# Earlier start and new pacing of the MLA half of the output projection (`fill_out`), between the last attention units and the GLA heads

A Trainium2 kernel in Tile, reviewed for correctness before it was run.

## The reference

~~~python
import jax, jax.numpy as jnp
from jax import lax
import numpy as np
D_MODEL = 2048
BATCH = 1
SEQ = 512
DEPTH = 1
MLA_HEADS = 8
MLA_Q_RANK = 512
MLA_KV_RANK = 256
MLA_NOPE_DIM = 128
MLA_ROPE_DIM = 64
MLA_QK_DIM = MLA_NOPE_DIM + MLA_ROPE_DIM
MLA_V_DIM = 128
MLA_WIDTH = MLA_HEADS * MLA_V_DIM
ROPE_THETA = 10000.0
Q_BLOCK = 128
NEG_INF = -1e30
GLA_HEADS = 4
GLA_VALUE_DIM = D_MODEL // 2
GLA_KEY_DIM = GLA_VALUE_DIM // 2
GLA_HEAD_K = GLA_KEY_DIM // GLA_HEADS
GLA_HEAD_V = GLA_VALUE_DIM // GLA_HEADS
GLA_GATE_RANK = 16
GLA_GATE_TAU = 16.0
GLA_CHUNK = 64
MIX_WIDTH = MLA_WIDTH + GLA_VALUE_DIM
IN_SPLITS = (MLA_Q_RANK, MLA_KV_RANK, MLA_ROPE_DIM,
             GLA_KEY_DIM, GLA_KEY_DIM, GLA_VALUE_DIM, GLA_GATE_RANK, GLA_VALUE_DIM)
IN_COLS = sum(IN_SPLITS)
D_FF = -(-8 * D_MODEL // (3 * 256)) * 256
N_MOD = 6
RMS_EPS = 1e-6
kernel_name = "hybrid_mla_gla_sandwich_adaln_block"
def rms_norm(x, w, eps=RMS_EPS):
    xf = x.astype(jnp.float32)
    y = xf * lax.rsqrt(jnp.mean(xf * xf, axis=-1, keepdims=True) + eps)
    return (y * w.astype(jnp.float32)).astype(x.dtype)
def split_cols(z, sizes):
    out, start = [], 0
    for s in sizes:
        out.append(z[..., start:start + s])
        start += s
    return out
def rope_cos_sin(positions, dim):
    inv_freq = 1.0 / (ROPE_THETA ** (jnp.arange(0, dim, 2, dtype=jnp.float32) / dim))
    ang = positions.astype(jnp.float32)[..., None] * inv_freq
    return jnp.cos(ang), jnp.sin(ang)
def apply_rope(x, cos, sin):
    half = x.shape[-1] // 2
    x1 = x[..., :half].astype(jnp.float32)
    x2 = x[..., half:].astype(jnp.float32)
    out = jnp.concatenate([x1 * cos - x2 * sin, x2 * cos + x1 * sin], axis=-1)
    return out.astype(x.dtype)
def mla_mixer(c_q, c_kv, k_rope, positions, g_q, w_uq, g_kv, w_uk, w_uv):
    B, S, _ = c_q.shape
    H = MLA_HEADS
    q = (rms_norm(c_q, g_q) @ w_uq).reshape(B, S, H, MLA_QK_DIM)
    c_kv = rms_norm(c_kv, g_kv)
    k_nope = (c_kv @ w_uk).reshape(B, S, H, MLA_NOPE_DIM)
    v = (c_kv @ w_uv).reshape(B, S, H, MLA_V_DIM)
    cos, sin = rope_cos_sin(positions, MLA_ROPE_DIM)
    q_rope = apply_rope(q[..., MLA_NOPE_DIM:], cos[:, :, None, :], sin[:, :, None, :])
    k_rope = apply_rope(k_rope, cos, sin)
    q = jnp.concatenate([q[..., :MLA_NOPE_DIM], q_rope], axis=-1) * (MLA_QK_DIM ** -0.5)
    k = jnp.concatenate(
        [k_nope, jnp.broadcast_to(k_rope[:, :, None, :], (B, S, H, MLA_ROPE_DIM))], axis=-1)
    q = q.transpose(0, 2, 1, 3)
    k = k.transpose(0, 2, 1, 3)
    v = v.transpose(0, 2, 1, 3)
    nb = S // Q_BLOCK
    q_blocks = q.reshape(B, H, nb, Q_BLOCK, MLA_QK_DIM).transpose(2, 0, 1, 3, 4)
    k_pos = jnp.arange(S)
    def attend(args):
        q_blk, blk = args
        q_pos = blk * Q_BLOCK + jnp.arange(Q_BLOCK)
        s = jnp.einsum('bhqd,bhkd->bhqk', q_blk, k).astype(jnp.float32)
        s = jnp.where(k_pos[None, :] <= q_pos[:, None], s, NEG_INF)
        p = jax.nn.softmax(s, axis=-1).astype(v.dtype)
        return jnp.einsum('bhqk,bhkd->bhqd', p, v)
    o = lax.map(attend, (q_blocks, jnp.arange(nb)))
    return o.transpose(1, 0, 3, 2, 4).reshape(B, S, MLA_WIDTH)
def gla_mixer(q, k, v, a_lr, r, w_gate_up, b_gate, g_gla):
    B, S, _ = q.shape
    H, dk, dv, C = GLA_HEADS, GLA_HEAD_K, GLA_HEAD_V, GLA_CHUNK
    N = S // C
    f32 = jnp.float32
    log_a = jax.nn.log_sigmoid((a_lr @ w_gate_up + b_gate).astype(f32)) / GLA_GATE_TAU
    def chunked(t, d):
        return t.reshape(B, N, C, H, d).transpose(0, 3, 1, 2, 4).astype(f32)
    qc = chunked(q, dk) * (dk ** -0.5)
    kc = chunked(k, dk)
    vc = chunked(v, dv)
    bc = jnp.cumsum(chunked(log_a, dk), axis=3)
    b_last = bc[:, :, :, -1:, :]
    q_dec = qc * jnp.exp(bc)
    k_inv = kc * jnp.exp(-bc)
    k_dec = kc * jnp.exp(b_last - bc)
    causal = jnp.tril(jnp.ones((C, C), dtype=bool))
    attn = jnp.einsum('bhncd,bhnjd->bhncj', q_dec, k_inv)
    attn = jnp.where(causal, attn, 0.0)
    o_intra = jnp.einsum('bhncj,bhnjv->bhncv', attn, vc)
    d_state = jnp.einsum('bhncd,bhncv->bhndv', k_dec, vc)
    decay = jnp.exp(b_last[:, :, :, 0, :])
    def step(state, inp):
        q_n, ds_n, decay_n = inp
        o_n = jnp.einsum('bhcd,bhdv->bhcv', q_n, state)
        state = decay_n[..., None] * state + ds_n
        return state, o_n
    init = jnp.zeros((B, H, dk, dv), f32)
    _, o_inter = lax.scan(step, init, (jnp.moveaxis(q_dec, 2, 0),
                                       jnp.moveaxis(d_state, 2, 0),
                                       jnp.moveaxis(decay, 2, 0)))
    o = o_intra + jnp.moveaxis(o_inter, 0, 2)
    o = o.transpose(0, 2, 3, 1, 4).reshape(B, S, H, dv)
    o = rms_norm(o, g_gla) * jax.nn.silu(r.reshape(B, S, H, dv).astype(f32))
    return o.reshape(B, S, GLA_VALUE_DIM).astype(q.dtype)
def setup_inputs(seed: int = 0) -> dict:
    key = jax.random.key(seed)
    ks = jax.random.split(key, 24)
    f32 = jnp.float32
    L = DEPTH
    def nrm(k, shape, scale):
        return jax.random.normal(k, shape, f32) * scale
    def gain(k, shape):
        return 1.0 + 0.02 * jax.random.normal(k, shape, f32)
    offsets = jax.random.randint(ks[2], (BATCH, 1), 0, 4096, dtype=jnp.int32)
    positions = offsets + jnp.arange(SEQ, dtype=jnp.int32)[None, :]
    return {
        'x': nrm(ks[0], (BATCH, SEQ, D_MODEL), 1.0),
        'c': nrm(ks[1], (BATCH, D_MODEL), 1.0),
        'positions': positions,
        'w_ada': nrm(ks[3], (L, D_MODEL, N_MOD * D_MODEL), D_MODEL ** -0.5),
        'b_ada': nrm(ks[4], (L, N_MOD * D_MODEL), 0.01),
        'g_pre_mix': gain(ks[5], (L, D_MODEL)),
        'g_post_mix': gain(ks[6], (L, D_MODEL)),
        'w_in': nrm(ks[7], (L, D_MODEL, IN_COLS), D_MODEL ** -0.5),
        'g_q': gain(ks[8], (L, MLA_Q_RANK)),
        'w_uq': nrm(ks[9], (L, MLA_Q_RANK, MLA_HEADS * MLA_QK_DIM), MLA_Q_RANK ** -0.5),
        'g_kv': gain(ks[10], (L, MLA_KV_RANK)),
        'w_uk': nrm(ks[11], (L, MLA_KV_RANK, MLA_HEADS * MLA_NOPE_DIM), MLA_KV_RANK ** -0.5),
        'w_uv': nrm(ks[12], (L, MLA_KV_RANK, MLA_HEADS * MLA_V_DIM), MLA_KV_RANK ** -0.5),
        'w_gate_up': nrm(ks[13], (L, GLA_GATE_RANK, GLA_KEY_DIM), GLA_GATE_RANK ** -0.5),
        'b_gate': nrm(ks[14], (L, GLA_KEY_DIM), 0.1),
        'g_gla': gain(ks[15], (L, GLA_HEAD_V)),
        'w_out': nrm(ks[16], (L, MIX_WIDTH, D_MODEL), MIX_WIDTH ** -0.5),
        'g_pre_ffn': gain(ks[17], (L, D_MODEL)),
        'g_post_ffn': gain(ks[18], (L, D_MODEL)),
        'w_ffn_gate': nrm(ks[19], (L, D_MODEL, D_FF), D_MODEL ** -0.5),
        'w_ffn_up': nrm(ks[20], (L, D_MODEL, D_FF), D_MODEL ** -0.5),
        'w_ffn_down': nrm(ks[21], (L, D_FF, D_MODEL), D_FF ** -0.5),
    }
def reference(x, c, positions, w_ada, b_ada, g_pre_mix, g_post_mix, w_in, g_q, w_uq,
              g_kv, w_uk, w_uv, w_gate_up, b_gate, g_gla, w_out, g_pre_ffn, g_post_ffn,
              w_ffn_gate, w_ffn_up, w_ffn_down):
    for l in range(DEPTH):
        ada = jax.nn.silu(c) @ w_ada[l] + b_ada[l]
        shift_m, scale_m, gate_m, shift_f, scale_f, gate_f = [
            t[:, None, :] for t in jnp.split(ada, N_MOD, axis=-1)]
        h = rms_norm(x, g_pre_mix[l]) * (1.0 + scale_m) + shift_m
        z = h @ w_in[l]
        c_q, c_kv, k_rope, q_g, k_g, v_g, a_g, r_g = split_cols(z, IN_SPLITS)
        o_mla = mla_mixer(c_q, c_kv, k_rope, positions, g_q[l], w_uq[l],
                          g_kv[l], w_uk[l], w_uv[l])
        o_gla = gla_mixer(q_g, k_g, v_g, a_g, r_g, w_gate_up[l], b_gate[l], g_gla[l])
        o = jnp.concatenate([o_mla, o_gla], axis=-1) @ w_out[l]
        x = x + gate_m * rms_norm(o, g_post_mix[l])
        h = rms_norm(x, g_pre_ffn[l]) * (1.0 + scale_f) + shift_f
        f = (jax.nn.silu(h @ w_ffn_gate[l]) * (h @ w_ffn_up[l])) @ w_ffn_down[l]
        x = x + gate_f * rms_norm(f, g_post_ffn[l])
    return x
_drawn_inputs = setup_inputs
def setup_inputs(seed=0):
    import zlib
    import numpy as np
    out = dict(_drawn_inputs(seed))
    spreads = {}
    factors = {'g_pre_mix': 3.062,
     'g_post_mix': 5.035,
     'g_q': 8.0,
     'g_kv': 8.0,
     'g_gla': 16.941,
     'g_pre_ffn': 13.057,
     'g_post_ffn': 21.781}
    for name, (base, spread) in spreads.items():
        noise = np.random.default_rng([zlib.crc32(name.encode()), seed]).standard_normal(out[name].shape)
        drawn = base * np.exp(spread * noise) if base else spread * noise
        out[name] = __import__('jax').numpy.asarray(drawn.astype(out[name].dtype))
    for name, factor in factors.items():
        out[name] = (out[name] * factor).astype(out[name].dtype)
    return out
~~~

## The kernel before

This version passed the check below.

Parts that the change does not touch are left out, as marked.

~~~python
import itertools
import math
from contextlib import ExitStack, contextmanager
import numpy as np
import concourse.bass as bass
import concourse.tile as tile
from concourse import mybir
from concourse._compat import with_exitstack
F32 = mybir.dt.float32
F32R = mybir.dt.float32r
I32 = mybir.dt.int32
AF = mybir.ActivationFunctionType
ALU = mybir.AluOpType
AX = mybir.AxisListType
PSUM = bass.MemoryType.PSUM
DRAM = bass.MemoryType.DRAM
P = 128
S = 512
D = 2048
KT = D // P
DFF = 5632
NT = S // P
EPS = 1e-6
MAGIC = 12582912.0
N_T2 = 73
NBLK = DFF // 256
PRO = 6
ATT_SCALE = 192.0 ** -0.5
GLA_SCALE = 128.0 ** -0.5
ORDER = [[(k, b) for k in range(4) for b in range(4)], [(k, b) for b in range(4) for k in range(4)]]
# ... lines 31 to 38 left out
C_BADA, C_GPRE, C_GPOST, C_GPREF, C_GPOSTF, C_GQ, C_GKV, C_GGLA = 0, 96, 112, 128, 144, 160, 164, 166
N_COLS = 168
K_ID, K_MASK, K_U, K_PQ, K_PD, K_DD, K_TRI, K_FREQ = 0, 128, 256, 384, 512, 640, 768, 896
N_CST = 897
# ... lines 43 to 62 left out
def block_kernel(ctx, tc, x, c, pos, w_ada, cols, w_g1, w_kqvr, w_uq, w_uk, w_uv, wg17,
# ... lines 64 to 66 left out
    cp = ep(tc.tile_pool(name="cp", bufs=1))
    sp = ep(tc.tile_pool(name="sp", bufs=N_T2))
    wp = ep(tc.tile_pool(name="wp", bufs=4))
    sm = ep(tc.tile_pool(name="sm", bufs=8))
    pp = ep(tc.tile_pool(name="pp", bufs=4, space=PSUM))
    dp = ep(tc.tile_pool(name="dp", bufs=1, space=DRAM))
    V, A, T = nc.vector, nc.scalar, nc.tensor
# ... lines 74 to 81 left out
    def in_order():
# ... lines 83 to 85 left out
        for i in nc.cur_bb.bb.instructions[n0:]:
            if i.engine == mybir.EngineType.PE:
                if prev is not None:
                    tc.add_manual_dep(i, prev.name, mybir.DependencyInfo(
                        mybir.DependencyClass.NoSync, mybir.DependencyReason.DATA), reason="in order")
                prev = i
    def t2(dt=F32, n=512):
        return sp.tile([P, n], dt, tag="t2k", name=nm("t"))
    def bank(g):
        return pp.tile([P, 512], F32, tag="ps" + g, name=nm("ps"), bufs=4)
    def small(n, tag, bufs=8):
        return sm.tile([P, n], F32, tag=tag, name=nm(tag), bufs=bufs)
    crow = wp.tile([P, D], F32, tag="wr", name="crow")
    nc.scalar.dma_start(out=crow[0:1, :], in_=c)
    cs = cp.tile([P, N_CST], F32, name="cs")
    dma2(out=cs[:, :P], in_=cst[:, :P])
    pc = cp.tile([P, N_COLS], F32, name="pc")
# ... lines 103 to 107 left out
    cB = wp.tile([P, D], F32, tag="wr", name="cB")
    ones = cp.tile([P, P], F32, name="ones")
    V.memset(ones, 1.0)
    bias = cp.tile([P, 4], F32, name="bias")
# ... lines 112 to 116 left out
    U = cs[:, K_U:K_U + P]
# ... lines 118 to 134 left out
    def token_sums(sqs, n, add=True):
        while add and len(sqs) > 1:
            V.tensor_tensor(out=sqs[0], in0=sqs[0], in1=sqs[1], op=ALU.add)
            sqs = sqs[2:] + sqs[:1]
# ... lines 139 to 157 left out
    def load_split(src, nkt, ncol):
        raw = wp.tile([P, 2048], F32, tag="wr", name=nm("wr"))
# ... lines 160 to 162 left out
        for k0 in range(0, nkt, per):
            n = min(per, nkt - k0) * ncol
            r = raw[:, k0 * ncol:k0 * ncol + n]
            hi = wp.tile([P, 1024], F32R, tag="wh", name=nm("hi"), bufs=8)
            lo = wp.tile([P, 1024], F32R, tag="wh", name=nm("lo"), bufs=8)
# ... lines 168 to 182 left out
    adac = cp.tile([P, 96], F32, name="adac")
    def ada(j):
        raw = wp.tile([P, 2048], F32, tag="wr", name=nm("wr"))
# ... lines 186 to 188 left out
    b1 = cp.tile([P, 32], F32, name="b1")
    V.tensor_scalar(b1[:, 0:16], pc[:, 16:32], 1.0, None, op0=ALU.add)
    V.tensor_scalar(b1[:, 16:32], pc[:, 64:80], 1.0, None, op0=ALU.add)
    scol = cp.tile([P, 32], F32, name="scol")
    shcol = cp.tile([P, 32], F32, name="shcol")
    ggcol = cp.tile([P, 32], F32, name="ggcol")
# ... lines 195 to 200 left out
    def gate_rows(i, rows):
# ... lines 202 to 206 left out
        ps, rowd = bank("B"), dp.tile([16, P], F32, name=f"gg{i}")
# ... lines 208 to 258 left out
    def spill(tiles, name):
        res = []
        for t in tiles:
            d = dp.tile([P, 512], F32, name=nm(name))
# ... lines 263 to 269 left out
    def g1_sweep(k0, k1, ahead, w=None):
        pss = [bank("A") for _ in range(4)] + [bank("B") for _ in range(3)]
        for k in range(k0, k1):
            if k % 2 == 0 and k > 0:
                w = load_split(w_g1[k // 2], 2, 896)
            if len(hT) < min(KT, k + 1 + ahead):
# ... lines 276 to 281 left out
    def two_sweep(c0, q0, q1, token_major, ahead):
        pss = [bank("A") for _ in range(4)] + [bank("B") for _ in range(4)]
        for kq in range(q0, q1):
            for half in range(2):
# ... lines 286 to 288 left out
                for k in range(4):
                    for b in range(4):
                        first, last = kq == q0 and k == 0, kq == q1 - 1 and k == 3
                        if token_major:
                            mm3(pss[4 * half + b], cut(hT[4 * kq + k], b * P, P), w[k], first, last)
# ... lines 294 to 376 left out
    def fill_qk():
        for half in range(2):
            pss = [bank("A") for _ in range(4)]
            for kq in (2, 3):
                w = load_split(w_kqvr[half, kq], 4, 512)
                for _ in range(4):
                    next(more)
                for k, b in ORDER[kq == 3]:
                    mm3(pss[b], cut(w[k], b * P, P), hT[4 * kq + k], kq + k == 2, kq + k == 6)
# ... lines 386 to 389 left out
    def fill_vr():
        for ci in range(4):
            pss = [bank("A") for _ in range(4)]
            k0 = 2 if ci < 2 else 0
            for kq in range(k0, 4):
                w = load_split(w_kqvr[2 + ci, kq], 4, 512)
                for _ in range(3):
                    next(more)
                for k, b in ORDER[kq == 3]:
                    first, last = kq == k0 and k == 0, kq + k == 6
                    if ci < 2:
                        mm3(pss[b], cut(hT[4 * kq + k], b * P, P), w[k], first, last)
# ... lines 402 to 415 left out
    mixm = [None] * 8
    def fill_out():
        todo = [(n, q) for n in range(4) for q in range(2)]
        ahead = load_split(w_out[0, 0], 4, 512)
        for i, (n, q) in enumerate(todo):
# ... lines 421 to 423 left out
            for _ in range(1 + q):
                next(more)
            if q == 0:
                pss = [bank("A") for _ in range(NT)]
# ... lines 428 to 435 left out
    fills = itertools.chain(fill_qk(), fill_vr())
    fill = lambda: next(fills, None)
    lowrank(cq[4:], 256, C_GKV)
    fill()
# ... lines 440 to 445 left out
        V.tensor_tensor(out=s, in0=swp_ps, in1=sinT, op=ALU.mult)
        V.tensor_tensor(out=dst, in0=dst, in1=s, op=ALU.add)
    krope = t2()
    ps1, ps2 = bank("B"), bank("B")
    T.matmul(ps1, lhsT=cs[:, K_DD:K_DD + P], rhs=akr, start=True, stop=True)
    T.matmul(ps2, lhsT=cs[:, K_PD:K_PD + P], rhs=akr, start=True, stop=True)
    rope(krope, ps1, ps2)
    a17 = t2()
    V.memset(a17[0:32, :], 1.0)
    V.tensor_copy(out=a17[0:16, :], in_=akr[0:16, :])
    cqn = [split_new(t) for t in cq[:4]]
    def v_half(half):
        w = load_split(w_uv[half], 2, 512)
        pss = [bank("B") for _ in range(4)]
        for k in range(2):
            for b in range(4):
                mm3(pss[b], cut(ckv[k], b * P, P), w[k], k == 0, k == 1)
        return evict(pss)
    def mla_proj(p):
        w = load_split(w_uq[p], 4, 384)
        pss = [bank("B") for _ in range(3)]
        for k in range(4):
            for b in range(3):
                mm3(pss[b], cut(w[k], b * P, P), cqn[k], k == 0, k == 3)
        qraw = t2()
        A.copy(out=qraw, in_=pss[2])
        qn = evict(pss[:2])
        sw = bank("B")
        T.matmul(sw, lhsT=cs[:, K_PQ:K_PQ + P], rhs=qraw, start=True, stop=True)
        qr = t2()
        rope(qr, qraw, sw)
        w = load_split(w_uk[p], 2, 256)
        pss = [bank("B") for _ in range(2)]
        for k in range(2):
            for b in range(2):
                mm3(pss[b], cut(w[k], b * P, P), ckv[k], k == 0, k == 1)
        return qn, qr, evict(pss)
    def scores(pj, h, i):
        qn, qr, kn = pj
        hh = h % 2
        rows = slice(64 * hh, 64 * hh + 64)
        W = (i + 1) * P
        qs = slice(i * P, (i + 1) * P)
        sc = bank("B")
        T.matmul(sc[:, :W], lhsT=qn[hh][:, qs], rhs=kn[hh][:, :W], start=True, stop=False)
        T.matmul(sc[:, :W], lhsT=qr[rows, qs], rhs=krope[rows, :W], start=False, stop=True)
        V.tensor_tensor(out=sc[:, qs], in0=sc[:, qs], in1=dmask, op=ALU.add)
        mx = small(1, "mx")
        V.tensor_reduce(out=mx, in_=sc[:, :W], axis=AX.X, op=ALU.max)
        V.tensor_scalar(mx, mx, -ATT_SCALE, None, op0=ALU.mult)
        pr = t2()
        sumc = small(1, "sum")
        A.activation(pr[:, :W], sc[:, :W], AF.Exp, scale=ATT_SCALE, bias=mx, accum_out=sumc)
        rc = small(1, "rc")
        V.reciprocal(rc, sumc)
        V.tensor_scalar(pr[:, :W], pr[:, :W], rc, None, op0=ALU.mult)
        return pr
    heads = {}
    def values(pr, vh, h, i):
        W = (i + 1) * P
        qs = slice(i * P, (i + 1) * P)
        pt = bank("B")
        for j in range(i + 1):
            T.transpose(pt[:, j * P:(j + 1) * P], pr[:, j * P:(j + 1) * P], ident)
        pT = t2()
        A.copy(out=pT[:, :W], in_=pt[:, :W])
        if i == 0:
            heads[h] = bank("B")
        po = heads[h]
        for j in range(i + 1):
            T.matmul(po[:, qs], lhsT=vh[j][:, (h % 4) * P:(h % 4 + 1) * P], rhs=pT[:, j * P:(j + 1) * P],
                     start=(j == 0), stop=(j == i))
        if i == NT - 1:
            o = t2()
            A.copy(out=o, in_=po)
            if h < 6:
                mixd[h] = spill([o], "mix")[0]
            else:
                mixm[h] = split_new(o)
    la, attz, gm = [], [], []
    def gla_gates():
        wg = t2()
        dma2(out=wg[:17, :], in_=wg17)
        gpre, gexp = [], []
        for t in range(NT):
            ps = bank("B")
            T.matmul(ps, lhsT=a17[0:17, t * P:(t + 1) * P], rhs=wg[:17, :], start=True, stop=True)
            g = t2()
            A.copy(out=g, in_=ps)
            gpre.append(g)
            e = t2()
            V.scalar_tensor_tensor(out=e, in0=g, scalar=-1.0, in1=g, op0=ALU.mult, op1=ALU.min)
            gexp.append(e)
        for e in gexp:
            A.activation(e, e, AF.Exp)
        for e in gexp:
            A.activation(e, e, AF.Ln, bias=one_b)
        for g, e in zip(gpre, gexp):
            V.scalar_tensor_tensor(out=g, in0=g, scalar=0.0, in1=e, op0=ALU.min, op1=ALU.subtract)
            la.append(g)
        gm.append(t2(I32))
        for t in range(NT):
            V.tensor_copy(out=gm[0][:, t * P:(t + 1) * P], in_=cs[:, K_TRI:K_TRI + P])
        for i in range(2):
            z = t2()
            V.memset(z, 0.0)
            attz.append(z)
    pend = []
    LOOK = 2
    def attend(pj, vh, h, i):
        pend.append((scores(pj, h, i), vh, h, i))
        if len(pend) > LOOK:
            values(*pend.pop(0))
    vg = []
    def gla_head(g):
        q_, k_ = fetch(qk[g]), fetch(qk[4 + g])
        if g % 2 == 0:
            vg[:] = [fetch(d) for d in vd[g // 2]]
        vt = list(vg)
        vo = (g % 2) * 256
        yield
        bc = bank("B")
        for t in range(NT):
            T.matmul(bc[:, t * P:(t + 1) * P], lhsT=la[t][:, g * P:(g + 1) * P], rhs=U, start=True, stop=True)
        e1, e2, e3 = t2(), t2(), t2()
        last = small(8, "last")
        bcv = bc.rearrange("p (n c) -> p n c", c=64)
        V.tensor_copy(out=last, in_=bcv[:, :, 63])
        A.activation(e1, bc, AF.Exp)
        A.activation(e2, bc, AF.Exp, scale=-1.0)
        V.tensor_tensor(out=e3.rearrange("p (n c) -> p n c", c=64), in0=bcv,
                        in1=last.unsqueeze(2).to_broadcast([P, 8, 64]), op=ALU.subtract)
        A.activation(e3, e3, AF.Exp, scale=-1.0)
        dec = small(8, "dec")
        A.activation(dec, last, AF.Exp)
        V.scalar_tensor_tensor(out=e1, in0=q_, scalar=GLA_SCALE, in1=e1, op0=ALU.mult, op1=ALU.mult)
        V.tensor_tensor(out=e2, in0=k_, in1=e2, op=ALU.mult)
        V.tensor_tensor(out=e3, in0=k_, in1=e3, op=ALU.mult)
        ev, od = dec[:, 0:8:2], dec[:, 1:8:2]
        f1, f2, dd = facs[g % 2] + [small(4, "dd")]
        V.tensor_copy(out=f1[:, 1:8:2], in_=ev)
        V.tensor_copy(out=f2[:, 0:8:2], in_=od)
        V.tensor_tensor(out=dd, in0=ev, in1=od, op=ALU.mult)
        e1x, e3x = t2(), t2()
        for dst, src, f in ((e3x, e3, f2), (e1x, e1, f1)):
            V.tensor_tensor(out=dst.rearrange("p (n c) -> p n c", c=64), in0=src.rearrange("p (n c) -> p n c", c=64),
                            in1=f.unsqueeze(2).to_broadcast([P, 8, 64]), op=ALU.mult)
        yield
        at = bank("B")
        for t in range(NT):
            s, s0, s1 = slice(t * P, (t + 1) * P), slice(t * P, t * P + 64), slice(t * P + 64, (t + 1) * P)
            T.matmul(at[:, s], lhsT=e2[:, s], rhs=e1[:, s], start=True, stop=True)
            T.matmul(at[0:64, s1], lhsT=e3[:, s0], rhs=e1[:, s1], start=True, stop=True)
        az = attz[g % 2]
        V.copy_predicated(out=az, mask=gm[0], data=at)
        kd = bank("B")
        for t in range(3):
            s = slice(t * P, (t + 1) * P)
            T.transpose(kd[:, s], e3x[:, s], ident)
        kdT = t2()
        A.copy(out=kdT[:, :3 * P], in_=kd[:, :3 * P])
        yield
        st, ds = [t2(), t2()], [bank("B"), bank("B")]
        half = lambda x, t: x[t // 2][:, (t % 2) * 256:(t % 2) * 256 + 256]
        for t in range(3):
            T.matmul(half(ds, t), lhsT=kdT[:, t * P:(t + 1) * P], rhs=vt[t][:, vo:vo + 256], start=True, stop=True)
        for t in range(3):
            if t == 0:
                V.tensor_copy(out=half(st, 0), in_=half(ds, 0))
            else:
                V.scalar_tensor_tensor(out=half(st, t), in0=half(st, t - 1), scalar=dd[:, t:t + 1], in1=half(ds, t),
                                       op0=ALU.mult, op1=ALU.add)
        yield
        rg = [fetch(rd[2 * g + b]) for b in range(2)]
        po = [bank("B"), bank("B")]
        sqs = [t2(), t2()]
        for b in range(2):
            vs = slice(vo + b * P, vo + (b + 1) * P)
            for t in range(NT):
                T.matmul(po[b][:, t * P:(t + 1) * P], lhsT=vt[t][:, vs], rhs=az[:, t * P:(t + 1) * P],
                         start=(t == 0), stop=False)
            for t in range(3):
                T.matmul(po[b][:, (t + 1) * P:(t + 2) * P], lhsT=half(st, t)[:, b * P:(b + 1) * P],
                         rhs=e1x[:, (t + 1) * P:(t + 2) * P], start=False, stop=(t == 2))
            A.activation(sqs[b], po[b], AF.Square)
            yield
        dg = token_sums(sqs, 256, False)
        yield
        r = spread(dg)
        for b in range(2):
            o = t2()
            V.scalar_tensor_tensor(out=o, in0=po[b], scalar=pc[:, C_GGLA + b:C_GGLA + b + 1], in1=r,
                                   op0=ALU.mult, op1=ALU.mult)
            V.tensor_tensor(out=o, in0=o, in1=rg[b], op=ALU.mult)
            mixg[2 * g + b] = o
    mixg = [None] * 8
    facs = [[cp.tile([P, 8], F32, name=nm("fac")) for _ in range(2)] for _ in range(2)]
    for f in facs[0] + facs[1]:
        V.memset(f, 1.0)
    gens = [gla_head(g) for g in range(4)]
    for p in range(4):
        if p % 2 == 0:
            vh = v_half(p // 2)
            if p == 0:
                fill()
        pj = mla_proj(p)
        if p == 0:
            fill()
        for u in range(8):
            attend(pj, vh, 2 * p + u // 4, u % 4)
            if u % 3 == 1:
                fill()
            if p == 3 and u in (0, 3):
                for h in range(u, u + 3):
                    mixm[h] = split_new(fetch(mixd[h]))
            if p == 3 and u == 2:
                gla_gates()
            if p == 3 and u == 5:
                next(gens[0])
                next(gens[0])
    while pend:
        values(*pend.pop(0))
    for _ in fills:
        pass
    chunks = fill_out()
    ggm = gate_rows(0, [t2() for _ in range(4)])
    with in_order():
        for slot in range(18):
            for g in range(4):
                step = slot - 4 * g
                if 0 <= step < 6:
                    next(gens[g], None)
                    next(chunks)
                    if step in (0, 3):
                        next(chunks)
                if step == -3:
                    next(gens[g])
                    next(gens[g])
        for _ in chunks:
            pass
    x1d = [dp.tile([P, D], F32, name=f"x1d{t}") for t in range(NT)]
    mixg = [split_new(o) for o in mixg]
    osum = cp.tile([P, 16], F32, name="osum")
    def second_norm(t):
        v = small(1, "v1")
        V.tensor_reduce(out=v, in_=osum[:, 4 * t:4 * t + 4], axis=AX.X, op=ALU.add)
        v = rsqrt(v, D)
        xs = small(4, "xs")
        xt = wp.tile([P, 2048], F32, tag="wr", name=nm("wr"))
        dma(out=xt, in_=x[t])
        for n in range(4):
            xs_ = xt[:, n * 512:(n + 1) * 512]
            V.scalar_tensor_tensor(out=og[t][n], in0=og[t][n], scalar=v, in1=xs_, op0=ALU.mult, op1=ALU.add)
            dma2(out=x1d[t][:, n * 512:(n + 1) * 512], in_=og[t][n])
            A.activation(xs_, og[t][n], AF.Square, accum_out=xs[:, n:n + 1])
        v2 = small(1, "v2")
        V.tensor_reduce(out=v2, in_=xs, axis=AX.X, op=ALU.add)
        v2 = rsqrt(v2, D)
        yield
        for n in range(4):
            y = t2()
            A.activation(y, og[t][n], AF.Copy, scale=v2)
            ps = bank("B")
            for k in range(4):
                T.transpose(ps[:, k * P:(k + 1) * P], y[:, k * P:(k + 1) * P], ident)
            for k in range(4):
                kk = 4 * n + k
                if kk % 2 == 0 and t % 2 == 0:
                    h2[t // 2][kk // 2] = t2()
                o = (kk % 2) * 256 + (t % 2) * P
                A.activation(h2[t // 2][kk // 2][:, o:o + P], ps[:, k * P:(k + 1) * P], AF.Identity,
                             scale=scol[:, 16 + kk:17 + kk], bias=shcol[:, 16 + kk:17 + kk])
            yield
    def parts(src):
        hi, lo = t2(F32R), t2(F32R)
        A.copy(out=hi, in_=src)
        V.tensor_tensor(out=lo, in0=src, in1=hi, op=ALU.subtract)
        return hi, lo
    def minus(out, a, b):
        V.tensor_tensor(out=out, in0=a, in1=b, op=ALU.subtract)
    h2 = [[None] * 8, [None] * 8]
    form = {n: [None] * 4 for n in ("a11", "a12", "a22", "s1", "s2", "s3", "s4")}
    def first_forms():
        for j in range(4):
            form["a11"][j] = parts(h2[0][j])
            yield
        for j in range(4):
            form["a12"][j] = parts(h2[0][4 + j])
            yield
    def more_forms():
        s2 = [None] * 4
        for j in range(4):
            a11, a21, a22 = h2[0][j], h2[1][j], h2[1][4 + j]
            s1 = t2()
            minus(s1, a21, a22)
            form["s1"][j] = parts(s1)
            minus(a21, a21, a11)
            form["s3"][j] = parts(a21)
            minus(a11, a11, s1)
            s2[j] = a11
            form["s2"][j] = parts(a11)
            yield
        for j in range(4):
            form["a22"][j] = parts(h2[1][4 + j])
            a12 = h2[0][4 + j]
            minus(a12, a12, s2[j])
            form["s4"][j] = parts(a12)
            yield
    norms = iter(())
    def advance(n):
        for _ in range(n):
            next(norms, None)
    def out_group(n, toks, steps=0):
        pss = {t: bank("A") for t in toks}
        for q in range(2):
            w = load_split(w_out[n, 2 + q], 4, 512)
            for k in range(4):
                for t in toks:
                    mm3(pss[t], cut(mixg[4 * q + k], t * P, P), w[k], q + k == 0, q + k == 4)
            advance(steps)
        for t in toks:
            o = og[t][n] = fetch(og[t][n])
            V.tensor_tensor(out=o, in0=pss[t], in1=o, op=ALU.add)
            A.activation(pss[t], o, AF.Square, accum_out=osum[:, 4 * t + n:4 * t + n + 1])
            V.tensor_tensor(out=o, in0=o, in1=ggm[n], op=ALU.mult)
    for n in range(1):
        out_group(n, range(NT))
    for th in range(2):
        toks = (2 * th, 2 * th + 1)
        for n in range(1, 4):
            out_group(n, toks, 3)
        advance(30)
        norms = itertools.chain(*[second_norm(t) for t in toks], (first_forms, more_forms)[th]())
    def wtile():
        return wp.tile([P, 1024], F32R, tag="wh", name=nm("wh"), bufs=8)
    def wparts(src):
        hi, lo = wtile(), wtile()
        A.copy(out=hi, in_=src)
        V.tensor_tensor(out=lo, in0=src, in1=hi, op=ALU.subtract)
        return hi, lo
    def raw_of(src):
        raw = wp.tile([P, 2048], F32, tag="wr", name=nm("wr"))
        dma(out=raw, in_=src)
        return raw
    def up_product(ps, w, f, s, first, last):
        for kk in range(4):
            rh = cut(form[f][2 * s + kk // 2], (kk % 2) * 256, 256)
            for b in range(2):
                mm3(ps[:, b * 256:(b + 1) * 256], cut(w, kk * 256 + b * P, P), rh,
                    first and kk + b == 0, last and kk + b == 4)
    def vadd(out, a, b):
        V.tensor_tensor(out=out, in0=a, in1=b, op=ALU.add)
    early = []
    for j in range(PRO):
        raws = [raw_of(w_fg[j, s]) for s in range(2)]
        q1, sg = t2(), t2()
        for f, o in (("a11", 0), ("a12", 1024)):
            ps = bank("A")
            for s in range(2):
                up_product(ps, wparts(raws[s][:, o:o + 1024]), f, s, s == 0, s == 1)
                advance(2)
            if f == "a11":
                A.copy(out=q1, in_=ps)
        vadd(sg, ps, q1)
        A.activation(sg, sg, AF.Silu)
        early.append((q1, sg))
    advance(30)
    gd = []
    def spill_parts(src):
        made = []
        for v in parts(src):
            d = dp.tile([P, 512], F32, name=nm("gd"))
            dma2(out=d, in_=v.bitcast(F32))
            made.append(d)
        return made
    def pair_forms(g1, g2):
        (a11, a21), (a12, a22) = g1, g2
        made = {}
        made["a11"], made["a12"], made["a22"] = [spill_parts(v) for v in (a11, a12, a22)]
        minus(a22, a21, a22)
        made["s1"] = spill_parts(a22)
        minus(a21, a21, a11)
        made["s3"] = spill_parts(a21)
        minus(a11, a11, a22)
        made["s2"] = spill_parts(a11)
        minus(a12, a12, a11)
        made["s4"] = spill_parts(a12)
        return made
    g = []
    for j in range(NBLK):
        pss = {}
        for s in range(2):
            gr, ur = raw_of(w_fg[j, s]), raw_of(w_fu[j, s])
            b11, b21, b12, b22 = gr[:, :1024], gr[:, 1024:], ur[:, :1024], ur[:, 1024:]
            def product(name, f, src, tag):
                if s == 0:
                    pss[name] = bank(tag)
                up_product(pss[name], wparts(src), f, s, s == 0, s == 1)
            if j >= PRO:
                product("q1", "a11", b11, "A")
                if s == 1:
                    q1 = t2()
                    A.copy(out=q1, in_=pss["q1"])
                product("q2", "a12", b21, "A")
                if s == 1:
                    sg = t2()
                    vadd(sg, pss["q2"], q1)
                    A.activation(sg, sg, AF.Silu)
            else:
                q1, sg = early[j]
            vadd(b11, b11, b12)
            vadd(b12, b12, b22)
            product("q5", "s1", b11, "A")
            product("r7", "s3", b12, "A")
            vadd(b11, b11, b22)
            product("r6", "s2", b11, "B")
            if s == 1:
                w_, c22 = t2(), t2()
                minus(q1, pss["r6"], q1)
                vadd(w_, pss["r7"], q1)
                vadd(q1, pss["q5"], q1)
                vadd(c22, pss["q5"], w_)
            vadd(b11, b11, b21)
            product("q4", "a22", b11, "B")
            if s == 1:
                minus(w_, pss["q4"], w_)
                A.activation(w_, w_, AF.Silu)
                V.tensor_tensor(out=c22, in0=c22, in1=w_, op=ALU.mult)
            product("r3", "s4", b22, "B")
            if s == 1:
                vadd(q1, pss["r3"], q1)
                V.tensor_tensor(out=q1, in0=q1, in1=sg, op=ALU.mult)
        g.append((q1, c22))
        if len(g) == 2:
# ... lines 880 to 944 left out
    fsum = cp.tile([P, 4 * NT + 1], F32, name="fsum")
    for t in range(NT):
        xt = wp.tile([P, 2048], F32, tag="wr", name=nm("wr"))
# ... lines 948 to 1003 left out
def kernel(**inputs):
# ... lines 1005 to 1008 left out
    args = [nc.dram_tensor(n, v.shape, mybir.dt.from_np(v.dtype), kind="ExternalInput").ap()
            for n, v in arrays.items()]
    args.append(nc.dram_tensor("y", (NT, P, D), F32, kind="ExternalOutput").ap())
# ... lines 1012 to 1016 left out
~~~

## The change

The output projection over the MLA heads is emitted in chunks that fill TensorE gaps. This version creates the `chunks` generator before the attention loop. It emits one chunk after the last attention unit and one after each of the two pending `values` calls, where TensorE would otherwise wait on softmax and eviction. In exchange, the GLA schedule drops its extra chunk at step 3, and the closing drain loop emits whatever is left.

~~~diff
--- before.py
+++ after.py
@@ -642,8 +642,9 @@
     facs = [[cp.tile([P, 8], F32, name=nm("fac")) for _ in range(2)] for _ in range(2)]
     for f in facs[0] + facs[1]:
         V.memset(f, 1.0)
     gens = [gla_head(g) for g in range(4)]
+    chunks = fill_out()
     for p in range(4):
         if p % 2 == 0:
             vh = v_half(p // 2)
             if p == 0:
@@ -662,22 +663,24 @@
                 gla_gates()
             if p == 3 and u == 5:
                 next(gens[0])
                 next(gens[0])
+            if p == 3 and u > 6:
+                next(chunks)
     while pend:
         values(*pend.pop(0))
+        next(chunks)
     for _ in fills:
         pass
-    chunks = fill_out()
     ggm = gate_rows(0, [t2() for _ in range(4)])
     with in_order():
         for slot in range(18):
             for g in range(4):
                 step = slot - 4 * g
                 if 0 <= step < 6:
                     next(gens[g], None)
                     next(chunks)
-                    if step in (0, 3):
+                    if step == 0:
                         next(chunks)
                 if step == -3:
                     next(gens[g])
                     next(gens[g])
~~~

## The check

The check is the build for the chip, then a run in the instruction-level simulator with its race detector on. The run must end, and the outputs must be finite and agree with the reference within bounds. The ways it can end:

A. it passes
B. a data race: two accesses to the same memory (SBUF, PSUM or DRAM) that nothing orders, a PSUM bank conflict among them
C. a semaphore race: a wait that different increments can meet, or an increment or clear that is not ordered with a wait and can change what the wait sees
D. deadlock or hang: instructions wait on each other for ever, whether the build finds the cycle, the simulator stops, or the run times out
E. NaN or inf turns up in an output or on the way
F. wrong values: finite, but they differ from the reference by more than the check allows
G. a read of memory that was never written or still holds another tile's data, or an access out of bounds
H. the build refuses the kernel: no space, an operand or instruction that the hardware rules do not allow, or a check of the builder such as low-precision accumulation
I. the chip stops the program with an error

## The review, before the run

**Heads read before they exist.** `fill_out` consumes `mixm`, which starts as `[None] * 8`.
- `mixm[0..2]` are set at p=3, u=0 and `mixm[3..5]` at u=3.
- `mixm[6]` is set at u=5, because `LOOK = 2` delays `values` by two units. `mixm[7]` is set in the last trip of `while pend`.
- The early pulls are one at u=7 (`u > 6`) and two in `while pend`, three in all.
- The old loop pulled 24 + 8 = 32 times with a bare `next`, over 8 `(n, q)` entries, which fits four yields per entry. Three pulls then stay inside (0, 0), which needs heads 0..3 only. Heads 4..7 come with the second entry, after all heads are set. Safe.

**Generator counts.** The new total is 3 + 24 + 4 = 31 bare pulls. The old 32 did not raise `StopIteration`, so 31 cannot. `for _ in chunks: pass` emits the rest. The `next(more)` calls total 16 + 36 + 12 = 64 in either order.

**PSUM tag A: least trust.** `fill_vr` and `fill_out` each hold four of the four A banks, and `fills` is drained only after the early pulls.
- Suppose `fills` still had a weight load to emit. `fill_out` would hold all eight `wh` tiles (`ahead` plus the next load) while waiting for A banks. `fill_vr` would hold the banks while waiting for `wh`. That is a slot cycle.
- The loads number 4 in `fill_qk` and 2+2+4+4 = 12 in `fill_vr`, 16 in all.
- The visible `fill()` calls are one after `lowrank`, two at p=0, and three per pair (u=1, 4, 7), which makes 15. The gap at lines 440 to 445 must hold `ckv`, the head of `rope`, and very likely the other `lowrank` with its own `fill()`. That makes 16.
- The u=7 `fill()` stands above the new `next(chunks)`, so the last load and its matmuls are emitted first.
- If only the last eviction trails in `for _ in fills`, it needs no `wh`.

**Weight tiles.** No `load_split` runs between the u=7 fill and the GLA block except in `fill_out`; `values`, `gate_rows` and `gla_head` show none. Two loads of four `wh` tiles fit the eight slots as they did before. If `cB` keeps a `wr` slot for the ada columns, three still serve the raw loads.

**t2 slots (73).** The early chunks run before any eviction and take no t2 tile. Chunk 8 moves from slot 4 to slot 3, where roughly 50 tiles are live: 16 for `mixm`, 4 `la`, 4 `ggm`, 4 `vg`, two heads and the evictions. Chunks 16 and 24 stay in slots 8 and 12. Chunk 32 moves into the drain.

**in_order.** The chain covers only TensorE instructions emitted inside the block. The first three chunks precede it and depend on nothing inside it. Writes to one bank across the boundary are ordered by tracked dependencies, so start and stop flags keep their sequence.

**GLA heads.** Each takes two early pulls plus six, against seven yields and an end, and the last uses `next(gens[g], None)`. B-bank order is unchanged.

**Gate rows.** `gate_rows(0, ...)` needs ada columns that the fills produce. The early chunk only pulls `more` further. `ggm` exists before any `fill_out` eviction is emitted.

**Numerics, layout, DRAM.** Operands, shapes and accumulation order per bank are unchanged. `rd` is still complete before any head fetches it, because `for _ in fills` stays ahead of the block.

Chances: A 0.87, B 0.01, C 0.01, D 0.07, E 0.005, F 0.01, G 0.01, H 0.01, I 0.005.

Forecast: A

## The result

The version passed the check.

## An earlier try

An earlier version of this change deadlocked:

~~~text
DeadlockException: Deadlock detected!
Tile ps_905_4034 (needed by I-4038, InstMatmult from kernel.py::178) is waiting for a slot of tag 'psA' of pool 'pp' (bufs=4); all of that tag's slots are held by ps_740_3435, ps_741_3436, ps_742_3437, ps_743_3438.
Tile hi_917_4072 (needed by I-4074, InstTensorCopy from kernel.py::168) is waiting for a slot of tag 'wh' of pool 'wp' (bufs=8); all of that tag's slots are held by hi_895_4013, hi_897_4017, hi_900_4023, hi_902_4027, lo_896_4014, lo_898_4018, lo_901_4024, lo_903_4028.
Tile wr_989_4402 (needed by I-4403, InstDMACopy from kernel.py::186) is waiting for a slot of tag 'wr' of pool 'wp' (bufs=4); all of that tag's slots are held by cB_110, wr_916_4070, wr_948_4247, wr_984_4392.
Tile ps_945_4231 (needed by I-4232, InstMatmult from kernel.py::597) is waiting for a slot of tag 'psB' of pool 'pp' (bufs=4); all of that tag's slots are held by ps_893_4009, ps_932_4165, ps_934_4186, ps_943_4221.
If the tiles on a line above must be live at the same time, raise bufs= for their tag or give some of them another tag.
  line 1015, in kernel: with tile.TileContext(nc) as tc:
~~~

From that version to this one:

~~~diff
--- before.py
+++ after.py
@@ -658,19 +658,19 @@
                 fill()
             if p == 3 and u in (0, 3):
                 for h in range(u, u + 3):
                     mixm[h] = split_new(fetch(mixd[h]))
             if p == 3 and u == 2:
                 gla_gates()
             if p == 3 and u == 5:
                 next(gens[0])
                 next(gens[0])
-            if p == 3 and u > 5:
+            if p == 3 and u > 6:
                 next(chunks)
     while pend:
         values(*pend.pop(0))
         next(chunks)
     for _ in fills:
         pass
     ggm = gate_rows(0, [t2() for _ in range(4)])
     with in_order():
         for slot in range(18):
~~~

## Which parts matter

Each of these was run through the same check:

- the change without its part at lines 666 to 670 (from `while pend:`) of the kernel before: passed the check
- the change without its part at lines 679 to 679 (from `if step in (0, 3):`) of the kernel before: was refused by the build ("StopIteration:  /   line 1016, in kernel: block_kernel(tc, *args) /   line 683, in block_kernel: next(chunks)")

## Why

**Weight slots against A banks.** This is the place that decides, and the earlier try shows how it breaks. Its only difference was `u > 5` instead of `u > 6`, so `fill_out` also ran at p=3, u=6, before the `fill()` of u=7.

The tile numbers can be counted out, assuming each `nm` call adds one and the hidden `next(more)` takes one raw tile.
- At u=6, `attend` names eight tiles, and the last is `ps_893`, the new `heads[7]`.
- The chunk pull then makes one load (894 to 898), a second (899 to 903), one raw tile (904) and four A banks (905 to 908).
- At u=7, `attend` names seven tiles (909 to 915). The `fill()` load follows as `wr_916` and `hi_917`.

In code order:
- `ps_740` to `ps_743` were taken first. Apart from `fill_out`, the code shown takes A banks during the attention loop only in `fill_qk` and `fill_vr`.
- The eight `wh` tiles 895 to 903 came next, then `ps_905`, then `hi_917`.

`ps_905` waits for the A banks, which are free only after the remaining matmuls of the fill. Those need the weights of `hi_917`. `hi_917` waits for `wh` slots held by the two loads of `fill_out`, which are released only by matmuls that need `ps_905`. That is a cycle.

In this version `fill()` at u=7 precedes `next(chunks)`, so the fill's load takes its `wh` slots first. Its matmuls need nothing of `fill_out`, so the banks and weights come free in turn. The pass implies that no later load in `for _ in fills` holds those banks up.

The waits for `wr_989` and `ps_945` come later in code. `wr_916`, one holder of `wr`, is stuck behind `hi_917`. How `ps_945` hangs on the cycle is not settled.

**Pull count.** The run that kept `if step in (0, 3):` raised StopIteration at line 683, the inner `next(chunks)`.
- The kernel before made 32 pulls without error, so the failing pull is at least the 33rd.
- With three early pulls, the last inner pull (g=3, step 3, slot 15) is the 30th of the block, hence the 33rd overall.
- So `fill_out` yields exactly 32 times. The new total is 3 + 24 + 4 = 31, and `for _ in chunks` takes the rest. With three early bare pulls, some cut of the later ones, such as `if step == 0:`, or a default as in `next(gens[g], None)`, is therefore needed.

**Early pulls in `while pend`.** The change without the part at lines 666 to 670 passed, so those pulls are not needed for correctness. In that run line 670 makes `chunks` anew. Whether the pull at u=7 was also left out is not settled.

**Heads.** `mixm[0..5]` are set by u=3, `mixm[6]` at u=5 through `LOOK = 2`, and `mixm[7]` in the last trip of `while pend`. If the 32 yields are spread evenly over the eight `(n, q)` entries, four each, three pulls stay in the first entry. That entry should use heads 0 to 3 only. The lines that index `mixm` are left out.

**Other pools.** `cB_110` does hold a `wr` slot, which leaves three for raw loads. That was enough here, as were the 73 `t2k` slots. The real peak of `t2k` is not shown, nor is where the last fill evicts its banks.

## On a chip

No chip run is shown. The Trainium skill's page "PSUM — Partial Sum Buffer" says that two engines on one bank and quadrant at once raise an error on silicon instead of stalling, so the new overlap of early chunks with evictions rests on the generated waits there too. Whether the earlier chunks save any time is shown by nothing here.

## The review in hindsight

The forecast was right, and the deciding step was the A-bank paragraph. It described the cycle that the earlier try hit: `fill_out` holding "all eight `wh` tiles" while waiting for A banks, and `fill_vr` holding the banks while waiting for `wh`. It then closed the case with "The u=7 `fill()` stands above the new `next(chunks)`", which is exactly the order that separates `u > 6` from `u > 5`.

One link was weaker than the rest. That u=7 carries the last load rested on a sixteenth `fill()` that "very likely" stands in lines left out. That was an honest inference, and the pass agrees with it.

The pull count was sound as well: 32 pulls had not raised, so 31 could not. The guess of four yields per entry fits the total of 32 that the StopIteration run fixes, and the guess that `cB` keeps a `wr` slot is confirmed by the deadlock message.

## What to carry to other kernels

When two generators that share slot pools are interleaved, list the order in which each takes its slots. A pull of the second placed before the last load of the first can close a cycle, each holding what the other needs, and moving it by one loop trip can decide. When bare `next()` calls are added early, count all of them against the generator's yields and take enough of the later ones away, or give them a default as in `next(gens[g], None)`; a draining loop emits what is left, but does not keep a surplus bare `next()` from raising.
